# A change to a kernel

A Trainium2 kernel in raw Bass. Each change is traced through the code before it is run; then its result is given, and at the end why.

## The inputs

From the reference program:

~~~python
D_MODEL = 1024
BATCH = 1
SEQ = 256
DEPTH = 2
HEAD_DIM = 64
NSA_HEADS = 6
NSA_KV_GROUPS = 2
NSA_REP = NSA_HEADS // NSA_KV_GROUPS
N_BRANCH = 3
CMP_LEN = 32
CMP_STRIDE = 16
CMP_HIDDEN = 2 * HEAD_DIM
SEL_BLOCK = 64
SEL_TOP_N = 16
WINDOW = 512
NSA_Q_BLOCK = 32
MLA_HEADS = 5
MLA_Q_RANK = 256
MLA_KV_RANK = 128
MLA_NOPE_DIM = 64
MLA_ROPE_DIM = 32
MLA_V_DIM = 64
ATTN_Q_BLOCK = 128
RET_HEADS = 5
RET_CHUNK = 128
ROPE_THETA = 500000.0
PARTIAL_ROPE_DIM = HEAD_DIM // 4
RET_THETA = 10000.0
D_FF = 4 * D_MODEL
NORM_EPS = 1e-6
NEG_INF = -1e30
FORCE_SCORE = 1e9
NSA_Q_W = NSA_HEADS * HEAD_DIM
NSA_KV_W = NSA_KV_GROUPS * HEAD_DIM
NSA_GATE_W = NSA_HEADS * N_BRANCH
MLA_OUT_W = MLA_HEADS * MLA_V_DIM
RET_W = RET_HEADS * HEAD_DIM
MIX_WIDTH = NSA_Q_W + MLA_OUT_W + RET_W
IN_SIZES = (NSA_Q_W, NSA_KV_W, NSA_KV_W, NSA_KV_W, NSA_KV_W, NSA_KV_W, NSA_KV_W, NSA_GATE_W,
            MLA_Q_RANK, MLA_KV_RANK, MLA_ROPE_DIM, RET_W, RET_W, RET_W, RET_W)
CTX_LEN = 256
def setup_inputs(seed=0):
    out = dict(first_inputs(seed))
    for name, value in second_inputs(seed + 1).items():
        if name != "x":
            out[name + "_2"] = value
    return out
def setup_inputs(seed=0):
    import zlib
    import numpy as np
    out = dict(_drawn_inputs(seed))
    spreads = {}
    factors = {'ln1_gain': 2.784,
     'cmp_pos_k': 8.0,
     'mla_q_norm': 8.0,
     'mla_kv_norm': 8.0,
     'ret_gn_gain': 6.633,
     'final_gain': 2.807,
     'ctx_2': 3.464,
     'ab_b_ada_2': 8.0,
     'ab_norm_g_2': 8.0,
     'ab_conv_b_2': 8.0,
     'ab_ln_g_2': 8.0,
     'ab_ln_b_2': 8.0,
     'ab_q_norm_g_2': 8.0,
     'ab_k_norm_g_2': 8.0,
     'cd_b_ada_2': 8.0,
     'cd_norm_g_2': 7.008,
     'cd_rpb_2': 8.0}
    for name, (base, spread) in spreads.items():
        noise = np.random.default_rng([zlib.crc32(name.encode()), seed]).standard_normal(out[name].shape)
        drawn = base * np.exp(spread * noise) if base else spread * noise
        out[name] = __import__('jax').numpy.asarray(drawn.astype(out[name].dtype))
    for name, factor in factors.items():
        out[name] = (out[name] * factor).astype(out[name].dtype)
    return out
~~~

## The kernel

This version passes the check below. Parts that the changes do not touch are left out, as marked.

~~~python
from contextlib import ExitStack, contextmanager
import numpy as np
import concourse.bass as bass
from concourse import mybir
F32 = mybir.dt.float32
F32R = mybir.dt.float32r
I32 = mybir.dt.int32
ALU = mybir.AluOpType
ACT = mybir.ActivationFunctionType
AX = mybir.AxisListType
P = 128
D = 1024
KC = D // P
SEQ = 256
TT = SEQ // P
# ... lines 16 to 31 left out
BANK = 512
NSA_H, NSA_G, NSA_R = 6, 2, 3
# ... lines 34 to 54 left out
LAYER_SLABS = [("w_in", W_IN_SLABS), ("ada_turn", 1), ("cmp_k", 1), ("cmp_v", 1), ("small", 1), ("ada_small", 1),
               ("ada_mix", 1), ("w_out", 2), ("ffn", 16)]
# ... lines 57 to 63 stand in the diff
CTX_GLU = "ctx_glu"
# ... lines 65 to 71 stand in the diff
    def __init__(self, engine, done):
        self.engine, self.done, self.n = engine, done, 0
# ... lines 74 to 77 left out
def slab_plan():
    halves, first, first_part, n_parts = [], {}, {}, 0
    uses = [((name, layer), name, layer * n, n) for layer in range(DEPTH) for name, n in LAYER_SLABS]
    uses += [(name, name, 0, n) for name, n in SECOND_SLABS]
    uses.insert([key for key, _, _, _ in uses].index(("ffn", DEPTH - 1)), (CTX_GLU, "ab_in", 0, 2))
    for key, name, at, n in uses:
        first[key], first_part[key] = len(halves), n_parts
        if key in ADA_AT:
# ... lines 86 to 103 left out
def build_program(nc, dram, out):
    plan, first, first_part = slab_plan()
    with ExitStack() as ctx:
        def sbuf(name, shape, dt=F32):
            return ctx.enter_context(nc.sbuf_tensor(name, shape, dt))
        ring = sbuf("ring", [P, SLOTS, HALF])
        w_hi, w_lo = sbuf("w_hi", [P, PARTS, PART], F32R), sbuf("w_lo", [P, PARTS, PART], F32R)
        x = sbuf("x", [P, 4, D])
        mixed = sbuf("mixed", [P, 4, D])
# ... lines 113 to 118 left out
        ada_rows = sbuf("ada_rows", [P, 3 * D])
        gate_rows = ada_rows[:, 0:2 * D].rearrange("p (v n) -> p v n", v=2)
        gain_rows = ada_rows[:, 0:D]
        ada = sbuf("ada", [P, 2, 24, 2])
        scales = sbuf("scales", [P, 2, 2, KC])
# ... lines 124 to 128 left out
        gates = nc.dram_tensor("gates", (D,), F32, kind="Internal").ap()
        gates_ab = nc.dram_tensor("gates_ab", (2, D), F32, kind="Internal").ap()
        skew = nc.dram_tensor("skew", (D_HEADS, N_DR, 2 * GRID_W * GRID_W), F32, kind="Internal").ap()
        banks = ctx.enter_context(nc.psum_tensor("banks", [P, 8, BANK], F32))
        half_landed = [ctx.enter_context(nc.semaphore(f"half_landed{i}")) for i in range(SLOTS)]
        half_used = ctx.enter_context(nc.semaphore("half_used"))
# ... lines 135 to 146 left out
        def load_half(sp, i):
            if i >= len(plan):
                return
            if i >= SLOTS:
                sp.wait_ge(half_used, i - SLOTS + 1)
# ... lines 152 to 165 left out
        def load_behind(sp, key, n_slabs, halves=2):
            for i in range(first[key], first[key] + halves * n_slabs):
                load_half(sp, i + SLOTS)
# ... lines 169 to 182 left out
        def split_lo(dve, key, q):
            n = first_part[key] + q
            dve.wait_ge(hi_ready, n + 1)
            nc.vector.tensor_tensor(w_lo[:, n % PARTS, :], part_source(key, q), w_hi[:, n % PARTS, :].bitcast(F32),
                                    ALU.subtract).then_inc(part_ready, 1)
            if q % 2 == 1:
                dve.wait_ge(part_ready, n + 1)
                dve.sem_inc(half_used, 1)
        next_key = {"ab_out": "cd_in", "cd_in": "cd_out", "between": "ab_in"}
# ... lines 192 to 206 left out
        def split_lo_piece(dve, key, q, i):
# ... lines 208 to 212 left out
            if i == PIECES - 1:
                here.then_inc(part_ready, 1)
                if q % 2 == 1:
                    dve.wait_ge(part_ready, n + 1)
                    dve.sem_inc(half_used, 1)
# ... lines 218 to 220 left out
        def split_ahead(split, engine, key):
            if key in next_key:
                for q in range(AHEAD):
                    split(engine, next_key[key], q)
# ... lines 225 to 227 left out
        def multiply(dst, left, right, first_one, last_one, shares_bank=False):
# ... lines 229 to 233 left out
        def adapt_products(pe, key, j, bank, signal=True):
            for h in range(2):
                i = first[key] + 2 * j + h
                w = ring[:, i % SLOTS, :].rearrange("p (k n) -> p k n", k=KC // 2)
                half_here(pe, i)
                for kk in range(KC // 2):
                    rows = slice(kk * GROUP_COLS, (kk + 1) * GROUP_COLS)
                    mm = nc.tensor.matmul(banks[rows, bank, :], cond_pad[:, h * (KC // 2) + kk, :], w[:, kk, :],
                                          start=(h == 0), stop=(h == 1))
                if signal:
                    mm.then_inc(half_used, 1)
        def keep_adapted(act, key, j, bank, rows):
            act.wait_ge(half_used, first[key] + 2 * j + 2)
            return nc.scalar.copy(rows, banks[:, bank, :])
        def turn_conditions(rows, dst):
            for f in range(4):
                mm = nc.tensor.matmul(dst[:, 4 * f:4 * f + 4], rows[:, f * P:(f + 1) * P], select[:, 0:4],
                                      start=True, stop=True)
            return mm
        def add_biases(kind, s, turned, n=1):
            f, b0 = slice(4 * s, 4 * (s + n)), (0, 36)[kind] + 4 * s
            return nc.vector.tensor_tensor(ada[:, kind, f, :], turned.rearrange("p (f v) -> p f v", v=4)[:, :, 0:2],
                                           feats2[:, b0:b0 + 4 * n].unsqueeze(2).broadcast_to([P, 4 * n, 2]), ALU.add)
# ... lines 257 to 261 left out
        def keep_busy(bank, n):
            for _ in range(n):
                nc.tensor.matmul(banks[:, bank, 0:P], ident[:], ident[:], start=True, stop=True)
# ... lines 265 to 271 left out
        def stage(*names):
            n_stages[0] += 1
            sems = [nc.alloc_semaphore(f"{n}_{n_stages[0]}") for n in names]
            if of_stage_ahead[0]:
                nc.clear_and_free_semaphores(of_stage_ahead[0])
            of_stage_ahead[0] = sems
            yield sems
        def accumulate(dst, pairs):
            n = len(pairs)
            for i, (lhsT, rhs) in enumerate(pairs):
                mm = nc.tensor.matmul(dst, lhsT, rhs, start=(i == 0), stop=(i == n - 1))
# ... lines 283 to 289 stand in the diff
            width = T * P
            span = width // per
# ... lines 292 to 295 left out
            def turned(c):
                return banks[:, 4 + c // shared % 4, c % shared * width:(c % shared + 1) * width]
            def loads(sp):
                if load_rest is not None:
                    load_rest(sp)
# ... lines 301 to 310 left out
            def on_vector(dve, early_split=None):
# ... lines 312 to 322 left out
                for c0 in range(0, KC, 2):
                    dve.wait_ge(norm_high, per * (c0 // shared + 1) * shared)
                    for c in (c0, c0 + 1):
                        if c >= 2:
                            dve.wait_ge(norm_low, c - 1)
                        for v in range(per):
                            cols = slice(v * span, (v + 1) * span)
                            nc.vector.tensor_scalar(spare[:, c % 2, cols], turned(c)[:, cols], scales[v][:, c:c + 1],
                                                    shifts[v][:, c:c + 1], ALU.mult, ALU.add).then_inc(norm_whole, 1)
# ... lines 332 to 349 left out
            def on_scalar(act, early_split=None):
# ... lines 351 to 353 left out
                for c in range(KC):
                    act.wait_ge(x_turned, c // shared + 1)
                    for v in range(per):
                        cols = slice(v * span, (v + 1) * span)
                        shift = {} if shifts is None else {"bias": shifts[v][:, c:c + 1]}
                        nc.scalar.activation(hi[:, c, cols], turned(c)[:, cols],
                                             ACT.Copy if shifts is None else ACT.Identity,
                                             scale=scales[v][:, c:c + 1], **shift).then_inc(norm_high, 1)
# ... lines 362 to 373 left out
            def on_tensor(pe):
                if load_rest is not None:
                    pe.wait_ge(zeros_here, 1)
                    for _ in range(5):
                        nc.tensor.matmul(banks[:, 0, 0:P], zeros, zeros, start=True, stop=True)
                    pe.wait_ge(ident_here, 16)
                    for n, t in enumerate(tiles):
                        pe.wait_ge(x_tile_here[t], 16)
                        for c in range(KC):
                            mm = nc.tensor.transpose(turned(c)[:, n * P:(n + 1) * P], x[:, t, c * P:(c + 1) * P], ident[:])
                            if n == T - 1 and c % shared == shared - 1:
                                mm.then_inc(x_turned, 1)
                    keep_busy(0, 6)
# ... lines 387 to 393 stand in the diff
                if shared == 1 and q < 2:
# ... lines 395 to 398 left out
        def multiply_slab(pe, key, s, hidden, width, tiles, norm=None, behind=None, tile_done=None):
            hi, lo = hidden
            for q in range(4):
                if norm is not None and s == 0:
                    norm["before_pair"](pe, q)
# ... lines 404 to 418 left out
        def multiply_features(pe, key, s, hidden, tokens, here=None, bank0=None):
            hi, lo = hidden
            bank0 = 4 * (s % 2) if bank0 is None else bank0
            for q in range(4):
# ... lines 423 to 426 left out
                for kk in range(2):
                    k = 2 * q + kk
                    for f in range(4):
                        cols = slice(f * P, (f + 1) * P)
                        left = (wh[:, kk, cols], wl[:, kk, cols])
                        right = (hi[:, k, 0:tokens], lo[:, k, 0:tokens])
                        if tokens == BANK:
                            mm = multiply(banks[:, bank0 + f, :], left, right, k == 0, k == KC - 1)
                        else:
                            mm = multiply(banks[:, bank0 + f // 2, (f % 2) * SEQ:(f % 2 + 1) * SEQ], left, right,
                                          k == 0 and f % 2 == 0, k == KC - 1, shares_bank=True)
                mm.then_inc(part_used, 1)
        def tile_here(engine, key, s, i, tiles, tile_done):
            if i < len(tiles) - 1:
                engine.wait_ge(tile_done, i + 1)
            else:
# ... lines 443 to 459 stand in the diff
                    if behind is not None:
                        behind(sp)
                @block.tensor
                def _(pe):
                    for t in range(4):
                        mm = nc.tensor.matmul(banks[:, VARIANCE, 4 * t:4 * t + 4], squares[:, t * P:(t + 1) * P],
                                              minus_half[:, 0:4], start=True, stop=True)
                    mm.then_inc(summed, 1)
                    for g, (blocks, _) in enumerate(groups):
                        if g >= 8:
                            pe.wait_ge((copied0, copied1)[g % 2], (g - 8) // 2 + 1)
# ... lines 471 to 473 left out
                        mm.then_inc(turned, 1)
                    if burst_bank < len(groups):
                        pe.wait_ge((copied0, copied1)[burst_bank % 2], burst_bank // 2 + 1)
                    adapt_products(pe, key, 0, burst_bank)
                    pe.wait_ge(rstd_ready, 1)
                    for t in range(4):
# ... lines 480 to 488 stand in the diff
                    nc.gpsimd.tensor_tensor(here, here, minus_half[:, 0:4], ALU.pow).then_inc(rstd_ready, 1)
                @block.vector
                def _(dve):
                    dve.wait_ge(summed, 1)
                    nc.vector.tensor_scalar(here, banks[:, VARIANCE, 0:16].rearrange("p (t n) -> p t n", n=4)[:, :, 0],
                                            -2.0 / BANK, EPS, ALU.mult, ALU.add).then_inc(variance_ready, 1)
                    for g, (_, copies) in enumerate(groups):
                        if g % 2 == 0:
                            dve.wait_ge(turned, g + 1)
                            for copy in copies:
# ... lines 499 to 506 stand in the diff
                        if g % 2 == 1:
                            act.wait_ge(turned, g + 1)
# ... lines 509 to 515 stand in the diff
            if engine is nc.scalar:
                if scale is None:
# ... lines 518 to 524 left out
        def ctx_rows(signals, c0=2, known=False):
            row_sums, row_rstd = sums[:, c0:c0 + 2], rstd[:, c0:c0 + 2]
            ctx_summed, ctx_step, ctx_rstd, ctx_scaled, ctx_scaled_too = signals
# ... lines 528 to 553 left out
        def ctx_chunks(signals, hidden, at, scale, shift, spare):
# ... lines 555 to 569 left out
            def lows(dve):
                for c in range(KC + 1):
# ... lines 572 to 578 left out
                    if c >= 1:
                        dve.wait_ge(ctx_whole, c)
                        nc.vector.tensor_tensor(lo[:, c - 1, at:at + SEQ], spare[:, (c - 1) % 2, :],
# ... lines 582 to 587 left out
        def project_features(key, hidden, fgT, qT, kT, v_rows, silu_z, fourier_y, tables, load_bias, mask_bias, norm_of,
                             ctx_norm):
            F, Q, K, V, Z = 0, 1, 2, 3, 4
            own, both = (0, 1), (0, 1, 2, 3)
            wf, dft_c, dft_t = tables
# ... lines 593 to 614 stand in the diff
                    for i in range(first[key], first[key] + 2 * 6):
# ... lines 616 to 621 stand in the diff
                @block.gpsimd
                def _(pool):
                    norm["gpsimd"](pool)
                    rows["gpsimd"](pool)
                @block.tensor
                def _(pe):
                    norm["tensor"](pe)
                    multiply_features(pe, key, F, hidden, SEQ, norm["before_pair"])
# ... lines 630 to 646 left out
                    pe.wait_ge(channels_copied, C_GROUPS)
                    for g in range(C_GROUPS):
                        a = channels[:, g, :, :]
                        accumulate(banks[:, 2 + g // 2, (g % 2) * SEQ:(g % 2 + 1) * SEQ],
                                   [(a[:, t, v * P:(v + 1) * P], dft_t[:, v, t, :]) for t in range(TT)
                                    for v in range(2)]).then_inc(tokens_ready, 1)
                    for g in range(C_GROUPS):
                        pe.wait_ge(tokens_copied, g // 2 + 1)
                        nc.tensor.matmul(banks[:, 6 + g // 2, (g % 2) * SEQ:(g % 2 + 1) * SEQ], wf[:, g, :],
                                         frT[:, g, :], start=True, stop=True).then_inc(product_ready, 1)
                    keep_busy(0, 6)
                @block.scalar
                def _(act):
# ... lines 660 to 679 left out
                        else:
                            last.then_inc(evacuated, 1)
                    for q in range(24):
                        split_own(split_hi, act, key, q)
                        if q == 2:
                            rows["square_scalar"]()
                        if q == 3:
                            rows["scale_scalar"](act)
                        if q >= 5 and q % 4 == 1:
                            copy_products(q // 4 - 1)
# ... lines 690 to 692 left out
                    split_ahead(split_hi, act, key)
                    copy_products(Z + 1)
                    for b in range(C_GROUPS // 2):
                        act.wait_ge(tokens_ready, 2 * b + 2)
                        nc.scalar.copy(frT[:, 2 * b:2 * b + 2, :],
                                       banks[:, 2 + b, :].rearrange("p (g s) -> p g s", g=2)).then_inc(tokens_copied, 1)
                @block.vector
                def _(dve):
                    norm["vector"](dve)
                    def gate(s):
                        dve.wait_ge(tanh_ready, s - Z + 1)
                        nc.vector.scalar_tensor_tensor(out=z_half(silu_z[:, 4 * (s - Z):4 * (s - Z) + 4, :], s),
                                                       in0=z_half(tanh_z, s), scalar=1.0, in1=z_banks(s), op0=ALU.add,
# ... lines 706 to 708 left out
                    for q in range(24):
                        split_own(split_lo, dve, key, q)
                        if q == 2:
# ... lines 712 to 717 stand in the diff
                            advance(masked, 1)
                        if q == 21:
                            gate(Z)
                        if q == 22:
                            for g in range(C_GROUPS):
                                dve.wait_ge(channels_ready, g + 1)
                                nc.vector.tensor_copy(channels[:, g, :, :], banks[:, (2, 3, 6, 7)[g], :].rearrange(
                                    "p (t n) -> p t n", t=TT)).then_inc(channels_copied, 1)
                    split_ahead(split_lo, dve, key)
                    gate(Z + 1)
                    for b in range(C_GROUPS // 2):
                        dve.wait_ge(product_ready, 2 * b + 2)
# ... lines 730 to 734 left out
        def out_project(key, turned_y, tiles, gates=None, ctx_hidden=None, spare=None, attended=None, own_squares=None):
            beside = ctx_hidden is not None
            own_means, own_start, own_root = sums[:, 0:4], sums[:, 4:6], rstd[:, 0:TT]
            if attended is not None:
                gated_y, silu_z = attended
            y_hi, y_lo = turned_y
            ROWS_BANK = (4, 5, 2, 3)
            with stage("own_added", "own_squared", "own_step", "own_rstd", "gated", "tile_done", "turned_here", "gate_done", "high_ready",
                       "low_ready", *CTX_ROW_SIGNALS, *CTX_SIGNALS) as (
                    own_added, own_squared, own_step, own_rstd, gated, tile_done, turned_here, gate_done, high_ready, low_ready,
                    *signals), nc.Block() as block:
                if beside:
                    rows = ctx_rows(signals[0:5], CTX_RSTD, True)
                    chunks = ctx_chunks(signals[5:9], ctx_hidden, 0, scales[:, 0, 1, :], ada[:, 0, 0:8, 1], spare)
                def rows_turned(g):
                    return banks[:, ROWS_BANK[g], :].rearrange("p (k s) -> p k s", k=2)
# ... lines 751 to 756 stand in the diff
                        if q == 0:
                            rows["scaled"](pe)
                            pe.wait_ge(low_ready, 4)
                            chunks["turn"]()
                    def here(pe, q):
                        if attended is None:
                            pe.wait_ge(low_ready, q + 1)
                        elif q >= 2:
                            pe.wait_ge(low_ready, 2 * q - 2)
                    if attended is not None:
# ... lines 767 to 778 left out
                    for s in range(2):
                        multiply_slab(pe, key, s, turned_y, BANK, tiles, norm={"before_pair": here},
                                      behind=turn_ctx if beside and s == 0 else None,
# ... lines 782 to 788 stand in the diff
                def _(act):
                    def high(g):
                        act.wait_ge(gate_done, g + 1)
                        nc.scalar.copy(y_hi[:, 4 + g, :], gated_y[g]).then_inc(high_ready, 1)
                    if attended is None:
# ... lines 794 to 796 left out
                    for q in range(8):
                        split_own(split_hi, act, key, q)
                        if attended is not None and q == 0:
# ... lines 800 to 808 left out
                    split_ahead(split_hi, act, key)
                    if own_squares is not None:
                        for s in range(2):
                            for t in range(TT):
                                act.wait_ge(own_added, len(tiles) * s + t + 1)
# ... lines 814 to 819 stand in the diff
                def _(pool):
                    if own_squares is not None:
# ... lines 822 to 830 left out
                def _(dve):
                    lows = chunks["lows"](dve) if beside else iter(())
                    def add_products(s):
                        cols = slice(s * BANK, (s + 1) * BANK)
                        products_done(dve, key, s)
                        if gates is not None:
                            for t in tiles:
                                nc.vector.tensor_tensor(mixed[:, t, cols], banks[:, 4 * s + t, :],
                                                        gates[t // 2][:, cols], ALU.mult).then_inc(gated, 1)
# ... lines 840 to 859 left out
                    for q in range(8):
# ... lines 861 to 866 left out
                        if attended is not None and q == 1:
# ... lines 868 to 873 left out
                            rows["scale_vector"](dve)
                        if q == 6:
                            add_products(0)
                        if q >= 2:
                            advance(lows, 3)
                    split_ahead(split_lo, dve, key)
                    advance(lows)
                    cols = slice(BANK, 2 * BANK)
                    for i, t in enumerate(tiles):
                        tile_here(dve, key, 1, i, tiles, tile_done)
                        src = banks[:, 4 + t, :]
                        if gates is not None:
                            nc.vector.tensor_tensor(mixed[:, t, cols], src, gates[t // 2][:, cols],
                                                    ALU.mult).then_inc(gated, 1)
                            dve.wait_ge(gated, len(tiles) + i + 1)
                            src = mixed[:, t, cols]
# ... lines 890 to 893 left out
        def attend(units, buffers, aside=None, aside_scalar=None):
# ... lines 895 to 897 left out
            TURN, VALUES, WEIGH = 2, 4, 5
            SUMS = 6
            with stage("scores_ready", "max_ready", "probs_ready", "probs_turned",
# ... lines 901 to 944 left out
                def _(dve):
# ... lines 946 to 950 left out
                    def step_both(i, w):
                        unit = units[i] if i < n_units else None
                        done = units[w] if w >= 0 else None
                        gates = None if done is None else done.get("gates")
# ... lines 955 to 1022 left out
        def attend_turned(units, buffers, finish_vector, finish_scalar):
            probs, probsT, nmax, total, inverse = buffers
            n_units = len(units)
            HELD, TURNED = probs.shape[1], probsT.shape[1]
            S, T = 0, 4
            TURN, VALUES, SCALE = 3, 5, 2
            SUMS = 6
            with stage("scores_ready", "max_ready", "probs_ready", "scaled", "probs_turned", "turned_copied",
# ... lines 1031 to 1125 left out
                def _(act):
# ... lines 1127 to 1138 left out
                    def copy_turned(i):
                        act.wait_ge(probs_turned, i + 1)
                        if i >= TURNED:
                            act.wait_ge(values_ready, i - TURNED + 1)
                        w = units[i]["width"]
                        nc.scalar.copy(probsT[:, i % TURNED, 0:w], banks[:, T + i % 2, 0:w]).then_inc(turned_copied, 1)
# ... lines 1145 to 1168 left out
        def first_block(share_hidden):
            with ExitStack() as local:
                def sb(name, shape, dt=F32):
                    return local.enter_context(nc.sbuf_tensor(name, shape, dt))
# ... lines 1173 to 1258 left out
                def load_rest(sp):
# ... lines 1260 to 1331 left out
        def scope(layer):
            with ExitStack() as local:
                yield lambda name, shape, dt=F32: local.enter_context(nc.sbuf_tensor(f"{name}_{layer}", shape, dt))
        def causal_unit(qT, kT, vs, causal, weigh, gates=None):
# ... lines 1336 to 1348 left out
        def project_and_prepare(layer, hidden, widths, proj, four, cosT, sinT, gn_gain, branch, find_angles,
# ... lines 1350 to 1352 left out
            with stage("evacuated", "dve_step", "pool_step", "sums_ready", "rstd_ready", "tanh_ready", "gain_here",
# ... lines 1354 to 1356 left out
                norm = norm_programs(signals, hidden, *norm_of, load_rest=load_rest, zeros=zeros)
# ... lines 1358 to 1695 left out
        def compress_and_retain(layer, proj, fT, kcT, vc, cmp_add, cmp_keep, branch, decay, four, groups):
# ... lines 1697 to 1703 left out
            SCORES, TURNED, VALUES = 0, 7, 3
# ... lines 1705 to 1722 left out
            with stage("cmp_scores", "dve_step", "shifted", "exp_ready", "probs_ready", "probs_turned", "probs_copied",
# ... lines 1724 to 1781 left out
                def _(dve):
# ... lines 1783 to 1812 left out
                    gates = branch[:, 0, :].rearrange("p (t h b) -> p t h b", t=TT, h=NSA_H)[:, :, :, 0]
# ... lines 1814 to 1843 left out
                def _(pool):
# ... lines 1845 to 1847 left out
                    nc.gpsimd.tensor_tensor(rstd[:, 0:NR], rstd[:, 0:NR], minus_half[:, 0:NR],
                                            ALU.pow).then_inc(rstd_ready, 1)
        def feed_forward(layer, sb2, hidden, norm_of, ctx_hidden):
# ... lines 1851 to 1863 left out
            with stage("relu_ready", "square_ready", "high_ready", "u_ready", "tile_done", "weights_here", "weights_half",
# ... lines 1865 to 1870 left out
                norm = norm_programs(signals[5:], hidden, *norm_of, power=-1)
                @block.sync
                def _(sp):
# ... lines 1874 to 1877 left out
                    if beside:
                        sp.dma_start(ctx_w, dram["conv_w"]).then_inc(weights_here, 16)
                        load_behind(sp, CTX_GLU, 2)
                        sp.dma_start(gain_rows, dram["final_gain"].broadcast_to([P, D])).then_inc(gain_here, 16)
                        for v in range(2):
                            sp.dma_start(gates_ab[v].rearrange("(c p) -> p c", p=P), ada[:, 0, 16:24, v],
                                         allow_slow_non_contiguous=True).then_inc(gates_out, 16)
# ... lines 1885 to 1891 left out
                def _(pool):
# ... lines 1893 to 1895 left out
                    if beside:
                        zero_pads(ctx_uT, zeroed)
                        step = InOrder(pool, two_step)
                        left, right, gained_means = sums[:, 0:2], sums[:, 2:4], sums[:, 4:6]
# ... lines 1900 to 1909 left out
                def _(pe):
# ... lines 1911 to 1953 left out
                    pe.wait_ge(half_used, first["cd_first"])
# ... lines 1955 to 1957 left out
                    for j in range(2):
                        pe.wait_ge(kept, j + 1)
# ... lines 1960 to 1962 left out
                def _(act):
# ... lines 1964 to 1994 left out
                    if beside:
# ... lines 1996 to 2006 left out
                        for j in range(2):
                            keep_adapted(act, "cd_first", j, j, cd_kept[:, j, :]).then_inc(kept, 1)
# ... lines 2009 to 2013 left out
                def _(dve):
# ... lines 2015 to 2054 left out
                    dve.wait_ge(norm["rstd"], 1)
# ... lines 2056 to 2079 left out
        def project_and_norm(key, turned_y, tiles, gate, gain, squares):
# ... lines 2081 to 2083 left out
            with stage("gain_here", "gated", "added", "tile_done", "squared", "pool_step", "rstd_ready", "gained",
# ... lines 2085 to 2088 left out
                def _(sp):
                    sp.dma_start(gain, dram["final_norm_g"].broadcast_to([P, D])).then_inc(gain_here, 16)
# ... lines 2091 to 2101 left out
                def _(act):
# ... lines 2103 to 2109 left out
                    for t in tiles:
                        act.wait_ge(gained, 2 + t + 1)
                        act.wait_ge(rstd_ready, t + 1)
# ... lines 2113 to 2115 left out
                def _(pool):
# ... lines 2117 to 2119 left out
                    for t in tiles:
# ... lines 2121 to 2123 left out
                        nc.gpsimd.tensor_tensor(each, each, minus_half[:, 0:1], ALU.pow).then_inc(rstd_ready, 1)
                @block.vector
                def _(dve):
# ... lines 2127 to 2152 left out
                    for i, t in enumerate(tiles):
                        dve.wait_ge(rstd_ready, t + 1)
                        half = finished[:, t, 0:BANK]
                        nc.vector.tensor_scalar(half, half, here[:, t:t + 1], None, ALU.mult).then_inc(left_normed, 1)
        def second_block(shared_hidden, free_shared):
            with ExitStack() as local:
                def sb(name, shape, dt=F32):
                    return local.enter_context(nc.sbuf_tensor(name, shape, dt))
# ... lines 2161 to 2166 left out
                with scope("ab") as sb2:
                    hidden = shared_hidden
                    turned_y = hidden
                    proj = sb2("proj", [P, 4, AB_N])
                    head_gains = sb2("head_gains", [P, 2 * HD])
                    axial = sb2("axial", [P, 2, TT, HD // 2])
                    ln_cols = sb2("ln_cols", [P, 16])
                    silu_z = [proj[:, c // 2, AB_Z0 + c % 2 * BANK:AB_Z0 + (c % 2 + 1) * BANK] for c in range(KC)]
                    conv_y = mixed[:, :, 0:BANK]
                    with scope("ab") as sb3:
                        conv_w = sb3("conv_w", [P, 4, CONV_W + 1])[:, :, 0:CONV_W]
                        uT = sb3("uT", [P, 4, SEQ + 2 * CONV_PAD])
                        sb3("to_line_3", [P, 8])
                        project_and_convolve("ab_in", hidden, proj, uT, conv_w, conv_b, head_gains, axial, ln_cols,
# ... lines 2181 to 2192 stand in the diff
                        heads = [i + kv * B_HEADS // 2 for kv in range(B_KV)]
                        vs = [[proj[:, t, AB_V0 + kv * HD:AB_V0 + (kv + 1) * HD] for t in range(4)]
# ... lines 2195 to 2250 left out
                    out_project("ab_out", turned_y, (0, 1, 2, 3), [gate_rows[:, v, :] for v in range(2)],
                                attended=([proj[:, g, AB_Q0:AB_Q0 + BANK] for g in range(4)], silu_z[4:8]),
# ... lines 2253 to 2352 left out
        def project_and_convolve(key, hidden, proj, uT, conv_w, conv_b, head_gains, axial, ln_cols, silu_z, conv_y,
# ... lines 2354 to 2363 left out
            with stage("evacuated", "tanh_ready", "glu_ready", "zeroed", "tap_done", "weights_here", "weights_half",
# ... lines 2365 to 2369 left out
                    nc.sbuf_tensor("ab_whole", [P, 2, SEQ], F32) as spare, \
                    nc.sbuf_tensor("ab_tanh", [P, 2 * SEQ], F32) as tanh, \
                    nc.sbuf_tensor("ab_squares", [P, HD], F32) as squares, nc.Block() as block:
                norm = norm_programs(signals, hidden, *norm_of, spare=spare)
                @block.sync
                def _(sp):
# ... lines 2376 to 2379 left out
                    sp.dma_start(ln_cols[:, 0:8], dram["rows"][0, 0:2 * BANK].rearrange("(c p) -> p c", p=P),
                                 allow_slow_non_contiguous=True).then_inc(ln_here, 16)
                    for v in range(2):
                        sp.dma_start(gate_rows[:, v, :], gates_ab[v:v + 1, :].broadcast_to([P, D])).then_inc(tables_here, 16)
# ... lines 2384 to 2561 left out
        def scatter_bias(sp):
# ... lines 2563 to 2565 left out
                         ).then_inc(skew_here, 16)
        def prepare_axial_heads(proj, gains, axial, flat, cd_rows):
# ... lines 2568 to 2574 stand in the diff
                def _(sp):
                    load_behind(sp, "cd_heads", SLABS)
                @block.tensor
                def _(pe):
                    for j in range(SLABS):
                        adapt_products(pe, "cd_heads", j, j)
# ... lines 2581 to 2587 stand in the diff
                        here = qk[:, tiles, h0:h1, :]
                        last = nc.vector.tensor_tensor(
# ... lines 2590 to 2592 left out
                def _(act):
# ... lines 2594 to 2598 left out
                    for j in range(SLABS):
                        keep_adapted(act, "cd_heads", j, j, cd_rows[:, j, :]).then_inc(kept, 1)
                @block.vector
                def _(dve):
# ... lines 2603 to 2611 left out
                    dve.wait_ge(turned, SLABS)
                    add_biases(1, ADA_AT["cd_heads"][1], banks[:, TURNED, 0:16 * SLABS], SLABS)
        right, shared_hidden = ctx.enter_context(ExitStack()), []
        def share_hidden():
            right.enter_context(nc.sbuf_tensor("to_line_right", [P, 24], F32, side="right"))
            for n in ("shared_hi", "shared_lo"):
                shared_hidden.append(right.enter_context(nc.sbuf_tensor(n, [P, KC, 2 * SEQ], F32R, side="right")))
# ... lines 2619 to 2636 left out
    cols = [c for pair in NSA_PAIRS for h in pair for c in range(h * HD, (h + 1) * HD)]
# ... lines 2638 to 2677 left out
    cols = list(range(AB_Q0))
# ... lines 2679 to 2688 left out
    tiles = lambda v: np.ascontiguousarray(np.asarray(v).reshape(-1, P, D).transpose(1, 0, 2))
# ... lines 2690 to 2710 left out
    for to, of in (("ab_ada", "ab_w_ada_2"), ("ab_out", "ab_w_out_2"), ("cd_ada", "cd_w_ada_2"),
                   ("cd_in", "cd_w_in_2"), ("cd_out", "cd_w_out_2")):
# ... lines 2713 to 2736 left out
~~~

## The check

Each version is built for the chip and then run in the instruction-level simulator with its race detector on. The run must end, and the outputs must be finite and agree with the reference within bounds. A version can fail by a data race, a semaphore race, a deadlock, NaN or inf, wrong values, a read of memory that it has not written, or a refusal by the build. The simulator fills memory that was never written with NaN and refuses most reads of bytes that still belong to an earlier tile.

## Change 1, to the kernel above

~~~diff
--- before.py
+++ after.py
@@ -57,7 +57,7 @@
 ADA_NAMES = ("ab_ada", "cd_ada")
 ADA_AT = {("ada_turn", 0): (0, 0, 1), ("ada_small", 0): (0, 1, 1), ("ada_mix", 0): (0, 2, 1),
           ("ada_turn", 1): (0, 3, 1), ("ada_small", 1): (0, 4, 1), ("ada_mix", 1): (0, 5, 1),
-          "cd_first": (1, 0, 2), "cd_heads": (1, 2, 3), "cd_turn": (1, 5, 1)}
+          "cd_first": (1, 0, 2), "cd_heads": (1, 2, 2), "cd_turn": (1, 4, 1), "cd_late": (1, 5, 1)}
 WHOLE = ("cmp_k", "cmp_v", "small")
 COL_GROUPS, GROUP_COLS = 4, 32
 GLU, GLU_COLS = "ab_glu", BANK // 2
@@ -65,7 +65,8 @@
 FFN_GROUPS = DFF // BANK
 FFN_ORDER = [("w_up", 0)] + [u for g in range(1, FFN_GROUPS) for u in (("w_up", g), ("w_down", g - 1))]
 FFN_ORDER.append(("w_down", FFN_GROUPS - 1))
-SECOND_SLABS = [("cd_first", 2), ("ab_in", 6), ("cd_heads", 3), ("cd_turn", 1), ("ab_out", 2), ("cd_in", 6), ("cd_out", 2)]
+SECOND_SLABS = [("cd_first", 2), ("ab_in", 6), ("cd_heads", 2), ("cd_turn", 1), ("ab_out", 2), ("cd_late", 1),
+                ("cd_in", 6), ("cd_out", 2)]
 SMALL_W = 2 * 480 + 640 + 2 * HD
 UQ0, UKV0, W2K0, W2V0 = 0, 960, 1600, 1664
 class InOrder:
@@ -283,7 +284,8 @@
             return mm
         NORM_SIGNALS = ("squares_summed", "norm_step", "norm_rstd", "scaled", "scaled_too", "x_turned", "norm_high",
                         "norm_whole", "norm_low")
-        def norm_programs(signals, hidden, tiles, scales, shifts=None, spare=None, load_rest=None, power=None, zeros=None):
+        def norm_programs(signals, hidden, tiles, scales, shifts=None, spare=None, load_rest=None, power=None, zeros=None,
+                          behind=None):
             (squares_summed, norm_step, norm_rstd, scaled, scaled_too, x_turned, norm_high, norm_whole,
              norm_low) = signals
             T, per = len(tiles), len(scales)
@@ -387,7 +389,9 @@
                     return
                 for b in range(4):
                     turn(b)
-                if shifts is not None:
+                if behind is not None:
+                    behind()
+                elif shifts is not None:
                     keep_busy(0, 8)
             def before_pair(pe, q):
                 low_here(pe, 2 * q + 2)
@@ -443,17 +447,15 @@
                 products_done(engine, key, s)
         def products_done(engine, key, s):
             engine.wait_ge(part_used, first_part[key] + 4 * (s + 1))
-        rstd_rows = ada_rows[:, 2 * D:2 * D + BANK]
+        rstd_rows, turn_row = ada_rows[:, 2 * D:2 * D + BANK], ada_rows[:, 2 * D + BANK:3 * D]
+        late_row = rstd_rows
         def transpose_groups(groups, burst, behind=None):
             key, burst_bank, rows = burst
             squares = mixed[:, 0, BANK:2 * BANK]
             here = rstd[:, 48:52]
             VARIANCE, SPREAD = 6, 7
-            row_here = banks[:, VARIANCE, 64:80]
-            with stage("turned", "copied0", "copied1", "summed", "variance_ready", "rstd_ready", "spread_ready", "kept",
-                       "row_turned") as (
-                    turned, copied0, copied1, summed, variance_ready, rstd_ready, spread_ready, kept,
-                    row_turned), nc.Block() as block:
+            with stage("turned", "copied0", "copied1", "summed", "variance_ready", "rstd_ready", "spread_ready") as (
+                    turned, copied0, copied1, summed, variance_ready, rstd_ready, spread_ready), nc.Block() as block:
                 @block.sync
                 def _(sp):
                     load_behind(sp, key, 1)
@@ -480,9 +482,7 @@
                         mm = nc.tensor.matmul(banks[:, SPREAD, t * P:(t + 1) * P],
                                               rstd[:, 48 + t:49 + t].broadcast_to([P, P]), ident[:], start=True, stop=True)
                     mm.then_inc(spread_ready, 1)
-                    pe.wait_ge(kept, 1)
-                    turn_conditions(rows, row_here).then_inc(row_turned, 1)
-                    keep_busy(burst_bank, 3)
+                    keep_busy(VARIANCE, 5)
                 @block.gpsimd
                 def _(pool):
                     pool.wait_ge(variance_ready, 1)
@@ -499,8 +499,6 @@
                                 last = copy(nc.vector, banks[:, g % 8, :])
                             last.then_inc(copied0, 1)
                     find_scales(1)
-                    dve.wait_ge(row_turned, 1)
-                    add_biases(1, ADA_AT[key][1], row_here)
                 @block.scalar
                 def _(act):
                     for g, (_, copies) in enumerate(groups):
@@ -509,7 +507,7 @@
                             for copy in copies:
                                 last = copy(nc.scalar, banks[:, g % 8, :])
                             last.then_inc(copied1, 1)
-                    keep_adapted(act, key, 0, burst_bank, rows).then_inc(kept, 1)
+                    keep_adapted(act, key, 0, burst_bank, rows)
                     act.wait_ge(spread_ready, 1)
                     nc.scalar.copy(rstd_rows, banks[:, SPREAD, :])
         def copy_out(engine, dst, src, scale=None, bias=None):
@@ -593,22 +591,24 @@
             channels = mixed[:, 0:2, :].rearrange("p a (g t n) -> p (a g) t n", g=2, t=TT)
             frT = mixed[:, 2, :].rearrange("p (g s) -> p g s", g=C_GROUPS)
             with stage("evacuated", "bias_here", "tables_here", "gates_here", "tanh_ready", "channels_ready",
-                       "channels_copied", "tokens_ready", "tokens_copied", "product_ready",
+                       "gate_turned", "gate_biased", "channels_copied", "tokens_ready", "tokens_copied", "product_ready",
                        *CTX_ROW_SIGNALS, *CTX_SIGNALS, *NORM_SIGNALS) as (
                     evacuated, bias_here, tables_here, gates_here, tanh_ready, channels_ready,
-                    channels_copied, tokens_ready, tokens_copied, product_ready, *signals), \
+                    gate_turned, gate_biased, channels_copied, tokens_ready, tokens_copied, product_ready, *signals), \
                     nc.sbuf_tensor("cd_whole", [P, 2, SEQ], F32) as spare, \
                     nc.sbuf_tensor("tanh_z", [P, 4, SEQ], F32) as tanh_z, nc.Block() as block:
                 rows, chunks = ctx_rows(signals[0:5]), ctx_chunks(signals[5:9], hidden, SEQ, *ctx_norm, spare)
-                norm = norm_programs(signals[9:], hidden, *norm_of, spare=spare)
+                GATE = 3
+                def turn_gates():
+                    turn_conditions(turn_row, banks[:, GATE, 0:16])
+                    turn_conditions(late_row, banks[:, GATE, 16:32]).then_inc(gate_turned, 1)
+                norm = norm_programs(signals[9:], hidden, *norm_of, spare=spare, behind=turn_gates)
                 def z_banks(s):
                     return banks[:, 4 * (s % 2):4 * (s % 2) + 2, :]
                 def z_half(of, s):
                     return of.rearrange("p (b f) s -> p b (f s)", b=2)
                 @block.sync
                 def _(sp):
-                    sp.dma_start(gates.rearrange("(c p) -> p c", p=P), ada[:, 1, 16:24, 0],
-                                 allow_slow_non_contiguous=True).then_inc(gates_here, 16)
                     for dst, name in zip(tables, ("w_fourier", "dft_c", "dft_t")):
                         sp.dma_start(dst[:], dram[name]).then_inc(tables_here, 16)
                     bands = load_bias(sp, bias_here)
@@ -616,6 +616,9 @@
                         load_half(sp, i + SLOTS)
                         advance(bands, 6)
                     advance(bands)
+                    sp.wait_ge(gate_biased, 1)
+                    sp.dma_start(gates.rearrange("(c p) -> p c", p=P), ada[:, 1, 16:24, 0],
+                                 allow_slow_non_contiguous=True).then_inc(gates_here, 16)
                     sp.wait_ge(gates_here, 16)
                     sp.dma_start(gate_rows[:, 0, :], gates.unsqueeze(0).broadcast_to([P, D])).then_inc(gates_here, 16)
                     sp.wait_ge(gates_here, 32)
@@ -712,6 +715,9 @@
                             rows["square_vector"]()
                         if q == 3:
                             rows["scale_vector"](dve)
+                        if q == 5:
+                            dve.wait_ge(gate_turned, 1)
+                            add_biases(1, ADA_AT["cd_turn"][1], banks[:, GATE, 0:32], 2).then_inc(gate_biased, 1)
                         if 5 <= q < 9:
                             advance(lows, 4)
                         if 14 <= q < 22:
@@ -751,6 +757,8 @@
                 @block.sync
                 def _(sp):
                     load_behind(sp, key, 2)
+                    if attended is not None:
+                        load_behind(sp, "cd_late", 1)
                 @block.tensor
                 def _(pe):
                     def turn_ctx(q):
@@ -782,7 +790,8 @@
                                       tile_done=tile_done if s else None)
                     if attended is not None:
                         pe.wait_ge(gated, len(tiles))
-                        keep_busy(0, 12)
+                        adapt_products(pe, "cd_late", 0, 0)
+                        keep_busy(1, 6)
                     elif not beside:
                         keep_busy(6, 3)
                 @block.scalar
@@ -814,6 +823,7 @@
                                 nc.scalar.activation(own_squares[2 * s + t], x[:, t, s * BANK:(s + 1) * BANK], ACT.Square,
                                                      scale=D ** -0.5, accum_out=own_means[:, 2 * s + t:2 * s + t + 1]
                                                      ).then_inc(own_squared, 1)
+                        keep_adapted(act, "cd_late", 0, 0, late_row)
                         act.wait_ge(own_rstd, 1)
                         nc.scalar.activation(mixed[:, 0, :], x[:, 0, :], ACT.Copy, scale=own_root[:, 0:1])
                 @block.gpsimd
@@ -2181,12 +2191,11 @@
                                              silu_z, conv_y, ((0, 1), [sc[0][0]], [sh[0][0]]))
                     with scope("ab_heads") as sb3:
                         prepare_axial_heads(proj, head_gains, axial, sb3("four", [P, 4 * 640]),
-                                            proj[:, 0:3, 0:BANK])
+                                            proj[:, 0:2, 0:BANK])
                     hT = sb2("heads_T", [P, 5, 2 * SEQ])
-                    cd_row = sb2("cd_row", [P, BANK])
                     transpose_groups([([proj[:, t, AB_Q0 + i * P:AB_Q0 + (i + 1) * P] for t in range(4)],
                                        [lambda engine, bank, i=i: copy_out(engine, hT[:, i, :], bank)])
-                                      for i in range(5)], ("cd_turn", 5, cd_row[:]), scatter_bias)
+                                      for i in range(5)], ("cd_turn", 5, turn_row), scatter_bias)
                     units = []
                     for i in range(B_HEADS // 2):
                         lanes = [slice(kv * HD, (kv + 1) * HD) for kv in range(B_KV)]
@@ -2568,7 +2577,7 @@
             H = B_HEADS + B_KV
             qk = proj[:, :, AB_Q0:AB_Q0 + H * HD].rearrange("p t (h d) -> p t h d", h=H)
             temps = [flat[:, i * 640:(i + 1) * 640] for i in range(4)]
-            SLABS, TURNED = 3, 3
+            SLABS, TURNED = 2, 3
             with stage("dve_step", "rows_scaled", "kept", "turned") as (
                     dve_step, rows_scaled, kept, turned), nc.Block() as block:
                 @block.sync
@@ -2581,7 +2590,6 @@
                     for j in range(SLABS):
                         pe.wait_ge(kept, j + 1)
                         turn_conditions(cd_rows[:, j, :], banks[:, TURNED, 16 * j:16 * (j + 1)]).then_inc(turned, 1)
-                    keep_busy(7, 12)
                 def apply_gains(tiles):
                     T = tiles.stop - tiles.start
                     for h0, h1, gain in ((0, B_HEADS, gains[:, 0:HD]), (B_HEADS, H, gains[:, HD:2 * HD])):
~~~

### Trace

1. Hunks in order.
   - ADA_AT: `cd_heads` becomes (1, 2, 2), `cd_turn` (1, 4, 1), and `cd_late` (1, 5, 1) is new.
   - SECOND_SLABS: `cd_heads` goes from 3 to 2 slabs, and `cd_late` (1 slab, 2 halves) stands between `ab_out` and `cd_in`.
   - `norm_programs` gains `behind`, called in place of `keep_busy(0, 8)`.
   - `turn_row` is `ada_rows[:, 2D+512:3D]`; `late_row` is `rstd_rows`.
   - `transpose_groups` loses `kept`, `row_turned`, the turning and the bias addition.
   - `project_features` adds `gate_turned` and `gate_biased`, turns both rows into bank 3, adds biases at q == 5, and moves the gates DMA later.
   - `out_project` with `attended` loads behind `cd_late`, runs `adapt_products(pe, "cd_late", 0, 0)`, and keeps the row on the scalar engine.
   - `second_block` drops `cd_row` and passes `proj[:, 0:2, 0:BANK]`.
   - `prepare_axial_heads` uses SLABS = 2 and drops the busy matmuls.

2. Coverage of `ada[:, 1, ...]`. `cd_heads` writes 4·2 to 4·4, which is 8:16. `cd_turn` and `cd_late` together are one call with s = 4, n = 2: features 16:24, bias columns from 36 + 16 = 52 to 60, and source columns 0:32 of bank 3. That source views as 8 × 4, matching 8 features. The gates DMA reads `ada[:, 1, 16:24, 0]`, exactly that range, after `sp.wait_ge(gate_biased, 1)`. Shapes close.

3. Do the removed semaphores leave a waiter? `kept` and `row_turned` in `transpose_groups` had waits `pe.wait_ge(kept, 1)` and `dve.wait_ge(row_turned, 1)`; both go with their increments. In `prepare_axial_heads` the loops run over SLABS, so `kept` reaches 2 and `turned` reaches 2. `dve.wait_ge(turned, SLABS)` is met.

4. Who holds the two row buffers? `turn_row` is columns 2560:3072, outside `gate_rows` (0:2048) and `rstd_rows` (2048:2560). It is written by `keep_adapted(act, key, 0, burst_bank, rows)` and read in a later stage. `late_row` reuses `rstd_rows`, written in `transpose_groups`. Its readers are not all printed, but the new write comes in `out_project`, after the attention stage. No printed line shows a conflict.

5. Loading of the ring. `load_behind(sp, key, 2)` for `ab_out` issues four loads ahead, and `load_behind(sp, "cd_late", 1)` issues two more. `cd_in` follows with its twelve from `first["cd_in"]`. The sequence of half numbers is unbroken. Each load waits `half_used` ≥ i − SLOTS + 1, so `half_used` must mean "all halves below this number are consumed".

6. Does `half_used` keep that meaning in the changed `out_project`? Call L = `first["cd_late"]`, so `ab_out` has halves L−4 to L−1. The vector engine raises `half_used` in `split_lo`: at odd q, `dve.wait_ge(part_ready, n + 1)` and then `dve.sem_inc(half_used, 1)`. For q = 1, 3, 5, 7 the values are L−3, L−2, L−1, L.

   The tensor engine now raises the same semaphore in the same block: `if signal: mm.then_inc(half_used, 1)`, for h = 0 and h = 1. What orders its first increment after the vector engine's last for `ab_out`? Before it stands `pe.wait_ge(gated, len(tiles))`, with value 4. Those four increments come from `add_products(0)`, called at q == 6. That call precedes the two q = 7 actions, `then_inc(part_ready, 1)` and `sem_inc(half_used, 1)`.

   The tensor engine's slab 1 presumably also waits on `part_ready` for the last part. But `part_ready` rises before the vector queue performs its separate `sem_inc`, so that wait does not cover it either. No wait on `half_used` stands in this path.

7. Could `half_here(pe, i)` supply that order? Its body is left out. By its name and the `half_landed` semaphores it concerns landing of the half. The halves of `cd_late` were loaded long before the slots of `ab_out` were released, so landing does not depend on the last vector increment. The feed-forward use is telling about the protocol: it has `pe.wait_ge(half_used, first["cd_first"])` in the same block before that key's products are used. The new place has nothing equal to it.

8. Continue with the vector queue after q = 7. `split_ahead(split_lo, dve, key)` looks up `next_key["ab_out"]`, which is still `"cd_in"`, and runs `split(engine, "cd_in", q)` for q in `range(AHEAD)`. The value of AHEAD is left out. If it is at least 2, q = 1 executes another `sem_inc(half_used, 1)`, this time for half L+2. Nothing makes it wait for the tensor engine's increments for halves L and L+1. The parts count does not help, since `cd_late` is consumed straight from `ring`.

9. Hand run of the bad order with AHEAD = 2. After `ab_out`, `half_used` = L. The vector engine's early increment gives L+1. The tensor engine finishes h = 0 and gives L+2. The scalar engine's `act.wait_ge(half_used, first[key] + 2 * j + 2)` wants L+2 and passes while h = 1, with `stop=(h == 1)`, may still be writing bank 0. It would then copy a partial sum out of a bank being written. The Trainium skill (PSUM) states that a TensorE write and a ScalarE read on one bank and quadrant at once collide and are not arbitrated.

10. The loader shares the fault. `load_behind(sp, "cd_late", 1)` waits L+1 before overwriting the slot of half L. With the vector engine's early increment, L+1 is reached with half L unread, so the DMA can overwrite operands of `adapt_products`. Even for AHEAD = 1, step 6 leaves two engines' increments unordered under that wait: one from the tensor engine can stand in for the missing q = 7 increment and meet the wait for value L before half L−1 is released.

11. Do earlier adapted slabs have this shape? `cd_heads` and `cd_turn` run in blocks of their own with no `split_lo`, so one engine alone raises `half_used` there. `cd_late` is the slab printed beside both the current key's splits and the splits ahead across it.

12. Remaining places. Bank 0 for `cd_late` had slab 0's tile 0. The wait `gated` ≥ 4 shows the vector engine has read all four slab 0 banks, so the bank reuse closes. `keep_busy(1, 6)` targets bank 1, freed by the same wait. In `project_features`, bank 3 is clear of the norm's `turned` banks 4 to 7 and of F (banks 0 and 1) and Q (4 and 5). The vector engine reads it at q == 5, before V uses it. That closes on the printed bank formula.

13. Weighing. Rows, biases and bank reuse hold. The fault is `half_used`, raised by both TensorE and VectorE within the `ab_out` block with no order between them and awaited by SP and ScalarE. The bank read and slot overwrite are consequences of that wait passing for the wrong increment. The missing order exists on every schedule, so the race detector is expected to report a semaphore race first. A data race is the next possibility. The left-out body of `half_here` and the value of AHEAD leave a small reserve.

Verdict before the run: it fails with a semaphore race (chance of passing: 10 in 100).

### Result

The version failed with a data race.

~~~text
RaceCondition: Single-core race (core 0)
WRITE(ring) without proper synchronization with prior op READ(ring) which is PE instruction #5194, but this WRITE is only synchronized with PE instructions through #5169. The current op is SDMA packets on HWDGE queue of SP (qSPDynamicHW) engines 0,1,2,3,4,5,6,7,8,9,10,11,12,13,14,15 (#186 on engine 0).
Prior Instruction I-10731 :  PE Matmult wait:S[half_landed4]>=496 out=[dt.float32@banks_set:[[4096, 32], [1, 512]]] in=[dt.float32@ring_set+8192:[[10240, 128], [1, 512]], dt.float32@cond_pad_set:[[256, 128], [1, 32]]] start_tensor_calc=True stop_tensor_calc=False tile_size=(128, 32) tile_position=(0, 0) 
Current Instruction I-10506 :  SP DMACopy wait:S[half_used]>=145 out=[dt.float32@ring_set+8192:[[10240, 128], [1, 2048]]] in=[dt.float32@in_cd_in_set+526336:[[4096, 128], [1, 2048]]] queue=qSPDynamicHW mode=Copy oob_is_err=True cce_op=AluOpType.bypass single_packet=False ant_dge_precooked=True  update:S[half_landed4]+=16
~~~

## Trying a fix

Step 10 found this: `half_used>=145` guards a `cd_in` load, and VectorE's split-ahead increment can meet it before PE #5194 has read slot 4. A repair must order VectorE's `ab_out` increments, TensorE's two for `cd_late`, then VectorE's for `cd_in`, also curing step 6.

~~~diff
--- before.py
+++ after.py
@@ -791,4 +791,5 @@
                     if attended is not None:
                         pe.wait_ge(gated, len(tiles))
+                        pe.wait_ge(half_used, first["cd_late"])
                         adapt_products(pe, "cd_late", 0, 0)
                         keep_busy(1, 6)
@@ -887,4 +888,6 @@
                         if q >= 2:
                             advance(lows, 3)
+                    if attended is not None:
+                        dve.wait_ge(half_used, first["cd_in"])
                     split_ahead(split_lo, dve, key)
                     advance(lows)
~~~

The two waits make `half_used` rise in plan order, so every count names released halves. No cycle shows: TensorE waits for VectorE's q = 7, and VectorE then waits for TensorE's products, which need nothing later from VectorE on the printed lines. The risk is a hidden second fault in `project_features`: bank 3 holds the turned gates until q == 5, and the left-out context turning may write that bank earlier. Chance of passing: 77 in 100.

The patched version failed with a data race.

~~~text
PsumBankConflict: PSUM bank conflict (core 0): DVE READ(banks) and the earlier PE WRITE(banks) both use PSUM bank 3, partitions 0-31, and nothing orders them: the earlier instruction is PE instruction #5335 and engine DVE is only synchronized with PE instructions through #5303. Two engines may not access one 2048-byte PSUM bank within the same 32-partition quadrant at the same time, reads included and whether or not their bytes overlap (here partitions 0-127 on PE and 0-127 on DVE): the bank is one single-ported RAM per partition and the hardware does not arbitrate. On trn2 the NEFF runs to completion and NRT reports TRAINIUM_NC_ERROR_TYPE_PSUM_COLLISION (NRT_EXEC_COMPLETED_WITH_ERR, code 1004), a colliding read can return corrupted data and a colliding Activation or DVE write is mostly dropped; measured for every pairing of a PE write, an Activation read or write and a DVE read or write in one block, clean across quadrants and across banks. Order the two with a semaphore wait, or put them on different banks. (neuron-cc's scheduler fences such pairs, in a pass concourse does not run;
~~~

### A second try, on top of the first

The first try's cause held: the `ring` race is gone, and a fault it hid now shows. VectorE reads PSUM bank 3 while PE #5335 writes it; VectorE is ordered only through #5303. The message is cut before the instructions. The change puts the gates in bank 3 (`GATE = 3`) and reads them at q == 5, after `gate_turned`. Nothing then holds TensorE back from that bank. The writer is likely the context turning in the left-out lines after the F products: F itself writes banks 0 and 1, and K reaches bank 3 only with parts split after q == 5. Step 12 checked F, Q and V only. TensorE must wait for `gate_biased`. After F is the place: q == 5 needs at most F's products, and the turning likely follows.

~~~diff
--- before.py
+++ after.py
@@ -631,4 +631,5 @@
                     norm["tensor"](pe)
                     multiply_features(pe, key, F, hidden, SEQ, norm["before_pair"])
+                    pe.wait_ge(gate_biased, 1)
                     rows["scaled"](pe)
                     chunks["turn"]()
~~~

Every later TensorE write to bank 3 now follows VectorE's bias addition, whose increment completes its read. The new risk is a cycle: VectorE must reach q == 5 without TensorE work after F. The parts it waits for likely end within F, and the failing run reached the read ordered only through #5303. A write to bank 3 inside F's left-out hooks, or another hidden fault, remains possible. Chance of passing: 85 in 100.

The patched version passed the check.

The pass, not run on a chip, confirms the three waits together, not the second try's guess at left-out lines, that the context turning writes bank 3. They cure both faults. They give up overlap: TensorE holds after F, and VectorE holds q = 0 and the slab 1 tail, though q = 0 raises no count; the wait could follow it. "F, Q and V only" is false: step 12 also checked bank 3 against the norm's banks 4 to 7.

## Why change 1 failed

The rule comes from `load_half`: `half_used` must rise in plan order, because a load takes its value to mean that every half below it is consumed. Before the change `cd_in` followed `ab_out` directly, so VectorE alone counted across that border. A chip can be harmed: nothing holds the DMA back until TensorE has read the slot. How often it would strike is not run.

The second rule is the Trainium skill's (PSUM): two engines' accesses to one bank and quadrant need a semaphore between them, in both directions. `gate_turned` orders only the read after the turning; the later write needs an order of its own, which the second try gives with the wait on `gate_biased`. Before the change the norm's matmuls at that point were `keep_busy(0, 8)`, and the gate rows were turned in earlier blocks, so bank 3 held no gates here.

The trace in hindsight. Step 10 describes the first reported pair, but step 13 ranks it as a consequence and forecasts a semaphore race first; that the order is missing on every schedule does not decide which report comes first. The wait of L+1, the early vector increment and the unfinished read of half L already formed a definite data race once AHEAD is at least 2. The first run bears that value out, because a wait for L+1 that does not cover the `cd_late` matmul needs the increment of q = 1.

Step 12's closing of bank 3 is wrong, as the second run shows. It rests on "before V uses it", although V's banks are not printed, it omits K, and it takes no account of the left-out TensorE lines after F. Step 13's "bank reuse hold" falls with it.

Step 11 leaves out `cd_first`, which sits in the feed-forward block behind `pe.wait_ge(half_used, first["cd_first"])`, as step 7 says. Step 7 is wrong that both halves of `cd_late` were loaded long before the slots of `ab_out` were released: half L+1 is loaded by `load_behind(sp, key, 2)` behind a wait for L−3, so only after the first half of `ab_out` is released. Its conclusion stands, because that wait does not cover the last `ab_out` increment, to L.

Step 6's second fault, TensorE incrementing before that last increment, was not reported; the patched version lacks it through `pe.wait_ge(half_used, first["cd_late"])`. Step 9's early scalar copy was not seen in a run, and the VectorE wait removes it as well.

To carry over. When a slab is inserted between two keys of a shared consumption counter, check that no other engine's increment, such as that of a split ahead, can raise the counter past the new slab's halves before its reader has read them. Where the early count lets a DMA overwrite unread data, count that data race as a fault of its own in the forecast. When a result is parked in a PSUM bank, check that the bank's next writer is ordered after the read, by its own wait or through another, and do not close a bank on left-out lines.
